# A change to a kernel

A Trainium2 kernel in raw Bass. Each change is traced through the code before it is run; then its result is given, and at the end why.

## The inputs

From the reference program:

~~~python
D_MODEL = 1024
BATCH = 1
SEQ = 512
DEPTH = 2
N_MEM = 256
EPS = 1e-6
D_MIX = D_MODEL
MLA_HEADS = 8
MLA_NOPE = 64
MLA_ROPE = 32
MLA_V = 64
Q_LORA = 256
KV_LORA = 128
ROPE_THETA = 10000.0
Q_BLOCK = 128
MLA_WIDTH = MLA_HEADS * MLA_V
SG_HEADS = 8
SG_WIDTH = D_MIX - MLA_WIDTH
SG_HEAD_DIM = SG_WIDTH // SG_HEADS
CHUNK = 128
MEM_HEADS = 4
MEM_HEAD_DIM = D_MODEL // MEM_HEADS
D_FF = 2816
CONV_W = 3
IN_COLS = Q_LORA + KV_LORA + MLA_ROPE + 2 * SG_WIDTH
kernel_name = "hybrid_mla_gmlp_memory_convffn_encoder"
_drawn_inputs = setup_inputs
def setup_inputs(seed: int = 0) -> dict:
    key = jax.random.key(seed)
    ks = jax.random.split(key, 32)
    def nrm(k, shape, scale):
        return jax.random.normal(k, shape, jnp.float32) * scale
    def gain(k, shape):
        return 1.0 + 0.02 * jax.random.normal(k, shape, jnp.float32)
    L = DEPTH
    x = nrm(ks[0], (BATCH, SEQ, D_MODEL), 1.0)
    mem = nrm(ks[1], (BATCH, N_MEM, D_MODEL), 1.0)
    positions = (jnp.arange(SEQ, dtype=jnp.int32)[None, :]
                 + jax.random.randint(ks[2], (BATCH, 1), 0, 4096, dtype=jnp.int32))
    return {
        "x": x,
        "mem": mem,
        "positions": positions,
        "norm_mix_g": gain(ks[3], (L, D_MODEL)),
        "w_in": nrm(ks[4], (L, D_MODEL, IN_COLS), D_MODEL ** -0.5),
        "q_norm_g": gain(ks[5], (L, Q_LORA)),
        "w_uq": nrm(ks[6], (L, Q_LORA, MLA_HEADS * (MLA_NOPE + MLA_ROPE)), Q_LORA ** -0.5),
        "kv_norm_g": gain(ks[7], (L, KV_LORA)),
        "w_ukv": nrm(ks[8], (L, KV_LORA, MLA_HEADS * (MLA_NOPE + MLA_V)), KV_LORA ** -0.5),
        "sg_ln_g": gain(ks[9], (L, SG_WIDTH)),
        "sg_ln_b": nrm(ks[10], (L, SG_WIDTH), 0.02),
        "sg_w_s": nrm(ks[11], (L, SG_HEADS, CHUNK, CHUNK), 0.5 * CHUNK ** -0.5),
        "sg_b_s": gain(ks[12], (L, SG_HEADS, CHUNK)),
        "out_norm_mla_g": gain(ks[13], (L, MLA_WIDTH)),
        "out_norm_sg_g": gain(ks[14], (L, SG_WIDTH)),
        "w_out": nrm(ks[15], (L, D_MIX, D_MODEL), D_MIX ** -0.5),
        "norm_mem_g": gain(ks[16], (L, D_MODEL)),
        "mem_norm_g": gain(ks[17], (L, D_MODEL)),
        "w_mq": nrm(ks[18], (L, D_MODEL, D_MODEL), D_MODEL ** -0.5),
        "w_mkv": nrm(ks[19], (L, D_MODEL, 2 * D_MODEL), D_MODEL ** -0.5),
        "w_mo": nrm(ks[20], (L, D_MODEL, D_MODEL), D_MODEL ** -0.5),
        "norm_ffn_g": gain(ks[21], (L, D_MODEL)),
        "w_up": nrm(ks[22], (L, D_MODEL, 2 * D_FF), D_MODEL ** -0.5),
        "conv_w": nrm(ks[23], (L, CONV_W, 2 * D_FF), CONV_W ** -0.5),
        "conv_b": nrm(ks[24], (L, 2 * D_FF), 0.02),
        "w_down": nrm(ks[25], (L, D_FF, D_MODEL), D_FF ** -0.5),
        "final_norm_g": gain(ks[26], (D_MODEL,)),
    }
def setup_inputs(seed=0):
    import zlib
    import numpy as np
    out = dict(_drawn_inputs(seed))
    spreads = {}
    factors = {'q_norm_g': 5.062,
     'sg_ln_g': 8.0,
     'sg_ln_b': 8.0,
     'sg_b_s': 4.974,
     'out_norm_mla_g': 3.748,
     'out_norm_sg_g': 3.893,
     'norm_mem_g': 8.0,
     'mem_norm_g': 8.0,
     'norm_ffn_g': 3.752,
     'conv_b': 3.656,
     'final_norm_g': 2.814}
    for name, (base, spread) in spreads.items():
        noise = np.random.default_rng([zlib.crc32(name.encode()), seed]).standard_normal(out[name].shape)
        drawn = base * np.exp(spread * noise) if base else spread * noise
        out[name] = __import__('jax').numpy.asarray(drawn.astype(out[name].dtype))
    for name, factor in factors.items():
        out[name] = (out[name] * factor).astype(out[name].dtype)
    return out
~~~

## The kernel

This version passes the check below. Parts that the changes do not touch are left out, as marked.

~~~python
import numpy as np
from contextlib import ExitStack
import concourse.bass as bass
from concourse import mybir
F32 = mybir.dt.float32
F32R = mybir.dt.float32r
I32 = mybir.dt.int32
ALU = mybir.AluOpType
ACT = mybir.ActivationFunctionType
AXX = mybir.AxisListType.X
P = 128
DEPTH, SEQ, D, N_MEM = 2, 512, 1024, 256
KD = D // P
TT = SEQ // P
EPS = 1e-6
HEADS, NOPE, ROPE, VD = 8, 64, 32, 64
QK = NOPE + ROPE
Q_LORA, KV_LORA = 256, 128
# ... lines 19 to 21 left out
D_FF = 2816
FT = D_FF // P
SCALE = float(QK) ** -0.5
# ... lines 25 to 27 left out
AHEAD = 3
B_LAT = 0
B_U = B_LAT + 4
B_WV = B_U + 4
B_V = B_WV + 2
# ... lines 33 to 43 left out
BLOCKS = B_DN[1] + 10
assert BLOCKS % SPLIT == 0 and BLOCKS % RAW == 0
MIX, NQ, NKV, MLA, MTOK, MEM, FFN = range(7)
NORM_TILES = (8, 2, 1, 4, 8, 8, 8)
# ... lines 48 to 55 stand in the diff
Y0 = tuple(sum(Y_TILES[:m]) for m in range(N_NORMS + 1))
G_MIX, G_Q, G_KV, G_MLA, G_SG, G_MTOK, G_MEM, G_FFN = 0, 8, 10, 11, 15, 19, 27, 35
# ... lines 58 to 60 left out
GAIN = (G_MIX, G_Q, G_KV, G_MLA, G_MTOK, G_MEM, G_FFN)
# ... lines 62 to 68 left out
GATED_STEPS = ((6, 0), (6, 1), (6, 2), (6, 3))
# ... lines 70 to 74 left out
class Signal:
    def __init__(self, ctx, nc, name, per_layer, start=0):
        self.sem = ctx.enter_context(nc.semaphore(name))
        self.per_layer, self.start = per_layer, start
    def at(self, layer, n, later=0):
        return layer * self.per_layer + (n + self.start + later * self.per_layer)
def encoder_program(nc, blocks_d, xT_d, memT_d, pos_d, par_d, ln_d, fin_d, freq_d, out_d):
    with ExitStack() as ctx:
        def sb(name, shape, dt=F32):
            return ctx.enter_context(nc.sbuf_tensor(name, shape, dt))
        def sig(name, per_layer, start=0):
            return Signal(ctx, nc, name, per_layer, start)
# ... lines 87 to 89 left out
        raw = sb("raw", [P, RAW, BLK])
        w_hi = sb("w_hi", [P, SPLIT, BLK], F32R)
# ... lines 92 to 103 stand in the diff
        pt_hi = (arena[:, 16:20, :], h_hi[:, 0:4, :])
# ... lines 105 to 115 left out
        pm_lo = (h_lo[:, 0:2, :], h_lo[:, 2:4, :])
# ... lines 117 to 130 stand in the diff
        lin = work[:, 14:18, :]
        bn = small[:, 0:24].rearrange("p (a b) -> p a b", a=4)
# ... lines 133 to 140 stand in the diff
        ps = [ctx.enter_context(nc.psum_tensor(f"ps{i}", [P, SEQ], F32)) for i in range(8)]
# ... lines 142 to 145 left out
        lo_done = sig("lo_done", BLOCKS)
# ... lines 147 to 150 left out
        const_done = ctx.enter_context(nc.semaphore("const_done"))
        trig_dve = ctx.enter_context(nc.semaphore("trig_dve"))
        trig_act = ctx.enter_context(nc.semaphore("trig_act"))
# ... lines 154 to 161 left out
        ssq_done = sig("ssq_done", len(WIDE))
        nv_done = sig("nv_done", len(WIDE))
        ln_done = sig("ln_done", len(WIDE))
        r0_done = sig("r0_done", len(WIDE))
        y_done = sig("y_done", Y0[-1])
# ... lines 167 to 176 stand in the diff
        vg_done = sig("vg_done", 4)
        vn_done = sig("vn_done", 4)
        svh_done = sig("svh_done", 4)
        svl_done = sig("svl_done", 4)
# ... lines 181 to 184 left out
        vl_done = sig("vl_done", 4)
# ... lines 186 to 199 stand in the diff
        exp_done = sig("exp_done", HEADS * TT)
# ... lines 201 to 235 left out
        fh_done = sig("fh_done", FT)
# ... lines 237 to 243 stand in the diff
        def k_bank(h):
# ... lines 245 to 265 left out
        def _(gp):
            gp.memset(ones[:, :], 1.0).then_inc(const_done, 1)
            gp.memset(ident[:, :], 0.0).then_inc(const_done, 1)
# ... lines 269 to 282 stand in the diff
                                     ALU.subtract).then_inc(lo_done.sem, 1)
                def lows(b0, n):
                    with gp.Fori(0, n // SPLIT) as i:
                        for r in range(SPLIT):
# ... lines 287 to 329 stand in the diff
            act.sem_inc(used.sem, SPLIT)
            for n in range(DEPTH):
# ... lines 332 to 337 left out
            def hi_and_square(l, m, t, x_tiles, later=0):
# ... lines 339 to 344 left out
                if t >= 3:
                    act.wait_ge(add_done.sem, add_done.at(l, ADD0[m] + t - 2, later))
                act.activation(acc if t == 0 else sq[:, (t - 1) % 2, :], x[:, t, :], ACT.Square)\
                    .then_inc(sq_done.sem, 1)
            act.wait_ge(gain_in[0], 16)
# ... lines 350 to 357 stand in the diff
                    act.wait_ge(s.sem, s.at(l, n))
# ... lines 359 to 365 left out
                def ahead(b, i=0, step=0):
                    if b + AHEAD < BLOCKS:
                        split(b + AHEAD, i, step)
                def block_used(b):
                    need(used, b + 1)
                def squares(m, src, ready, acc_t=acc):
                    n = NORM_COLS[m]
                    for t in range(NORM_TILES[m]):
# ... lines 374 to 376 left out
                        if t >= 3:
# ... lines 378 to 390 stand in the diff
                        if t in blocks:
                            ahead(blocks[t])
                        need(y_done, Y0[m] + t + 1)
                        act.activation(dst(t), sq[:, t % 2, 0:n], ACT.Copy,
                                       scale=par[:, GAIN[m] + t:GAIN[m] + t + 1]).then_inc(nhi_done.sem, 1)
                def small_root(i):
                    act.preload_act_table_set("natural_log_exp_and_others")
                    need(s_v, i + 1)
                    act.activation(sm_r, sm_v, ACT.Ln).then_inc(s_ln.sem, 1)
                    need(s_ln, i + 1)
                    act.activation(sm_r, sm_r, ACT.Exp, scale=-0.5).then_inc(s_r0.sem, 1)
# ... lines 402 to 413 left out
                for j in range(2):
                    act.activation(cq_hi[:, j, :], ps[4 + j][:, :], ACT.Copy, scale=par[:, G_Q + j:G_Q + j + 1])\
                        .then_inc(nhi_done.sem, 1)
                    act.activation((acc, sq[:, 0, :])[j], ps[4 + j][:, :], ACT.Square).then_inc(sq_done.sem, 1)
                squares(NKV, lambda t: lat_kv, lambda t: need(lat_done, 1), acc_t=sq[:, 1, :])
# ... lines 419 to 428 stand in the diff
                act.dma_start(ln_gb.rearrange("p a n -> p (a n)"),
# ... lines 430 to 432 left out
                for t in range(TT):
# ... lines 434 to 437 left out
                    act.activation(v_hi[:, t, :], ps[BB[t]][:, :], ACT.Copy).then_inc(vh_done.sem, 1)
                for t in range(TT):
                    act.activation(u[:, t, :], ps[BA[t]][:, :], ACT.Gelu_apprx_tanh, scale=rs_tok[:, t:t + 1])\
# ... lines 441 to 468 stand in the diff
                    if t == 0 and h >= 2:
# ... lines 470 to 486 left out
                def gate_turned(f):
                    need(sg_turned, f + 1)
                    act.activation(h_hi[:, 4 + f, :], ps[2][:, :], ACT.Copy,
                                   scale=par[:, G_SG + f:G_SG + f + 1]).then_inc(sgh_done.sem, 1)
# ... lines 491 to 499 stand in the diff
                for b in range(B_V + 1, B_V + 4):
                    ahead(b)
                for t in range(TT):
# ... lines 503 to 506 left out
                    act.activation(vt[:, t, :], ps[BA[t]][:, :], ACT.Gelu_apprx_tanh, scale=rs_tok[:, t:t + 1])\
                        .then_inc(vg_done.sem, 1)
# ... lines 509 to 524 stand in the diff
                        copy_sums(h - 1)
                    if t == 2 and h in (2, 4, 6):
                        ahead(B_V + 4 + h // 2)
                    if (h, t) == (7, 0):
                        ahead(B_OUT)
                    if t == 3:
# ... lines 531 to 539 stand in the diff
                        g = SPLIT_STEPS.index((h, t))
                        need(vn_done, g + 1)
                        act.activation(sv_hi[:, g, :], vt[:, g, :], ACT.Copy).then_inc(svh_done.sem, 1)
# ... lines 543 to 580 left out
                for b in range(B_MV, B_MV + 4):
# ... lines 582 to 588 stand in the diff
                for g in range(2):
# ... lines 590 to 592 left out
                def mexps(i):
# ... lines 594 to 596 left out
                    act.activation(em[:, i % 4, :], ps[BM[i % 4]][:, 0:N_MEM], ACT.Exp, bias=nmx[:, i % 4:i % 4 + 1],
                                   scale=ms[:, i % TT:i % TT + 1], accum_out=sums[:, i % 4:i % 4 + 1])\
# ... lines 599 to 638 left out
                def up_group(half, r, i, step):
# ... lines 640 to 645 left out
                    for j in range(2):
                        for s in range(2):
# ... lines 648 to 651 left out
                            act.activation(conv[:, bank + 2 * j + s, :], lin[:, 2 * j + s, :], ACT.Identity,
                                           bias=cb, scale=cw).then_inc(tap1.sem, 1)
# ... lines 654 to 662 left out
                for half in range(2):
# ... lines 664 to 673 left out
                    for b in range(B_DN[half], B_DN[half] + 2 * GROUPS[half]):
                        ahead(b)
# ... lines 676 to 682 stand in the diff
                if t >= 3:
                    act.wait_ge(add_done.sem, add_done.at(DEPTH, t - 2))
                act.activation(sq[:, (t - 1) % 2, :], x[:, t, :], ACT.Square).then_inc(sq_done.sem, 1)
            act.preload_act_table_set("natural_log_exp_and_others")
            act.wait_ge(nv_done.sem, nv_done.at(DEPTH, 1))
# ... lines 688 to 691 left out
        def _(dve):
            pos_i = work[64:128, 2, :].bitcast(I32)
            pos, ang, kt, red = work[64:128, 3, :], work[64:128, 4, :], work[64:128, 5, :], work[64:128, 0, :]
            steps = [0]
# ... lines 696 to 707 stand in the diff
            prep(dve.tensor_scalar(kt, ang, float(1 / TWO_PI), freq[64:128, 2:3], ALU.mult, ALU.add))
            prep(dve.tensor_scalar(kt, kt, ROUND, None, ALU.add))
# ... lines 710 to 721 left out
            def low_and_add(l, m, t, later=0):
# ... lines 723 to 725 left out
                dve.scalar_tensor_tensor(out=h_lo[:, t, :], in0=x[:, t, :], scalar=g, in1=h_hi[:, t, :].bitcast(F32),
                                         op0=ALU.mult, op1=ALU.subtract).then_inc(nlo_done.sem, 1)
                if t >= 1:
                    dve.wait_ge(sq_done.sem, sq_done.at(l, TILE0[m] + t + 1, later))
                    if t >= 2:
                        dve.wait_ge(add_done.sem, add_done.at(l, ADD0[m] + t - 1, later))
# ... lines 732 to 739 stand in the diff
                    dve.wait_ge(sq_done.sem, sq_done.at(l, TILE0[m] + t + 1))
                    if t >= 2:
                        dve.wait_ge(add_done.sem, add_done.at(l, ADD0[m] + t - 1))
                    dve.tensor_tensor(acc[:, 0:n], acc[:, 0:n], sq[:, (t - 1) % 2, 0:n], ALU.add)\
                        .then_inc(add_done.sem, 1)
            def layer_tools(l):
                count = [0]
                def need(s, n):
                    dve.wait_ge(s.sem, s.at(l, n))
                def link(ins):
                    count[0] += 1
                    ins.then_inc(dve_step.sem, 1)
                    dve.wait_ge(dve_step.sem, dve_step.at(l, count[0]))
# ... lines 753 to 764 left out
                def apply(m, src, hi, lo):
# ... lines 766 to 771 left out
                    for t in range(NORM_TILES[m]):
# ... lines 773 to 775 left out
                        dve.scalar_tensor_tensor(out=lo(t), in0=sq[:, t % 2, 0:n],
                                                 scalar=par[:, GAIN[m] + t:GAIN[m] + t + 1], in1=hi(t).bitcast(F32),
                                                 op0=ALU.mult, op1=ALU.subtract).then_inc(nlo_done.sem, 1)
                def small_root(i, out=sm_t):
                    need(s_r0, i + 1)
                    link(dve.tensor_tensor(sm_t, sm_r, sm_r, ALU.mult))
# ... lines 782 to 788 stand in the diff
                    need(ssq_tok, TOK[m] + 1)
# ... lines 790 to 793 left out
                dve.tensor_scalar(sm_v, ps[1][:, 0:TT], 1.0 / D, EPS, ALU.mult, ALU.add).then_inc(s_v.sem, 1)
                newton(MIX)
# ... lines 796 to 802 stand in the diff
                    dve.scalar_tensor_tensor(out=cq_lo[:, j, :], in0=ps[4 + j][:, :], scalar=par[:, G_Q + j:G_Q + j + 1],
                                             in1=cq_hi[:, j, :].bitcast(F32), op0=ALU.mult, op1=ALU.subtract)\
                        .then_inc(nlo_done.sem, 1)
# ... lines 806 to 841 stand in the diff
                                      ALU.subtract).then_inc(kl_done.sem, 1)
                def maximum(i, mm, done, scores, minus_scale):
                    c = slice(i % 4, i % 4 + 1)
                    need(mm, i + 1)
                    link(dve.reduce_max(mx[:, c], scores, AXX))
                    dve.tensor_scalar(nmx[:, c], mx[:, c], minus_scale[:, i % TT:i % TT + 1], None, ALU.mult)\
                        .then_inc(done.sem, 1)
                def recip(i):
                    c = slice(i % 4, i % 4 + 1)
# ... lines 851 to 857 stand in the diff
                    dve.reciprocal(hrec[:, c], hsum[:, c]).then_inc(hrec_done.sem, 1)
# ... lines 859 to 900 left out
                for i in range(HEADS * TT):
# ... lines 902 to 914 left out
                    if (h, t) in STAT_STEPS:
# ... lines 916 to 918 left out
# ... lines 919 to 925 stand in the diff
                            need(ln_in, 16)
                        link(dve.tensor_scalar(vt[:, g, :], vt[:, g, :], mv[:, g, 0:1], sm_t[:, g:g + 1],
                                               ALU.subtract, ALU.mult))
                        link(dve.tensor_tensor(vt[:, g, :], vt[:, g, :], ln_gb[:, 0, :], ALU.mult))
                        dve.tensor_tensor(vt[:, g, :], vt[:, g, :], ln_gb[:, 1, :], ALU.add).then_inc(vn_done.sem, 1)
# ... lines 931 to 936 left out
                    if (h, t) == GATED_STEPS[-1]:
                        link(dve.tensor_tensor(sm_t, mv[:, :, 0], mv[:, :, 0], ALU.mult))
# ... lines 939 to 945 stand in the diff
# ... lines 946 to 974 left out
                for g in range(2):
                    for t in range(4 * g, 4 * g + 4):
                        low_and_add(l, MEM, t)
                    for j in range(4):
                        need(kmh_done, 4 * g + j + 1)
                        dve.tensor_tensor(km_lo[:, 4 * g + j, :], ps[(BB, BA)[g][j]][:, 0:N_MEM],
                                          km_hi[:, 4 * g + j, :].bitcast(F32), ALU.subtract).then_inc(kml_done.sem, 1)
# ... lines 982 to 988 stand in the diff
                for g in range(2):
                    for j in range(4):
                        need(qmh_done, 4 * g + j + 1)
                        dve.tensor_tensor(qm_lo[:, 4 * g + j, :], ps[(BA, BB)[g][j]][:, :],
                                          qm_hi[:, 4 * g + j, :].bitcast(F32), ALU.subtract).then_inc(qml_done.sem, 1)
# ... lines 994 to 1070 left out
                for half in range(2):
# ... lines 1072 to 1076 left out
                    for hf in range(2):
                        residual(B_DN[half] + GROUPS[half] * (hf + 1) - 1, ((BA, BB), (BB, BA))[half][hf], 4 * hf)
                        if half == 1 and hf == 0:
# ... lines 1080 to 1086 stand in the diff
            mean_square(MIX, 4)
            newton(MIX)
            for t in range(KD):
                dve.scalar_tensor_tensor(out=conv[:, t, :], in0=x[:, t, :], scalar=mix_g[:, DEPTH * KD + t:DEPTH * KD + t + 1],
                                         in1=rs, op0=ALU.mult, op1=ALU.mult).then_inc(out_done, 1)
        @block.tensor
        def _(pe):
            pe.wait_ge(const_done, 3)
            def layer(l):
                def need(s, n):
                    pe.wait_ge(s.sem, s.at(l, n))
                def block_ready(b, i=0, step=0):
                    pe.wait_ge(lo_done.sem, l * BLOCKS + i * step + (b + 1))
                def product3(out, a_hi, a_lo, b_hi, b_lo, first, last):
                    pe.matmul(out, a_hi, b_hi, start=first, stop=False)
                    pe.matmul(out, a_hi, b_lo, start=False, stop=False)
                    return pe.matmul(out, a_lo, b_hi, start=False, stop=last)
                def sum_squares(m, bank, acc_t=acc):
                    n = NORM_COLS[m]
                    if NORM_TILES[m] > 1:
                        need(add_done, ADD0[m + 1])
                    else:
                        need(sq_done, TILE0[m] + 1)
                    pe.matmul(ps[bank][:, 0:n], ones[:, :], acc_t[:, 0:n], start=True, stop=True)\
                        .then_inc(ssq_done.sem, 1)
                def token_sums(m, bank):
                    need(add_done, ADD0[m + 1])
                    for t in range(TT):
                        last = pe.matmul(ps[bank][:, t:t + 1], acc[:, P * t:P * t + P], ones[:, 0:1], start=True, stop=True)
                    last.then_inc(ssq_tok.sem, 1)
# ... lines 1117 to 1163 left out
                    return lambda k: need(nlo_done, TILE0[m] + k + 1)
# ... lines 1165 to 1178 stand in the diff
                block_ready(B_WV)
# ... lines 1180 to 1188 left out
                def q_proj(h):
# ... lines 1190 to 1201 left out
                    last.then_inc(qp_mm.sem, 1)
                def k_proj(h):
                    b = B_HEAD[h // 2]
# ... lines 1205 to 1211 stand in the diff
                             True, True).then_inc((used if h % 2 else kp_mm).sem, 1)
                def scores(i):
# ... lines 1214 to 1227 stand in the diff
                        need(ptl_done, i - 1)
# ... lines 1229 to 1317 left out
                project_tokens(B_MV, (4, 5), mt_hi, mt_lo, lambda k: None)
# ... lines 1319 to 1325 stand in the diff
                def mscores(i):
# ... lines 1327 to 1342 left out
                def mattend(h):
# ... lines 1344 to 1346 left out
                    for j in range(2):
                        f = 2 * h + j
                        c = slice((f % 4) * P, (f % 4) * P + P)
                        for k in range(MT):
                            at = 2 * k + f // 4
# ... lines 1352 to 1379 left out
                for half in range(2):
# ... lines 1381 to 1394 left out
                    for hf in range(2):
                        need(scaled, 4 * (g0 + GROUPS[half] - 1 + hf))
# ... lines 1397 to 1403 stand in the diff
def _pack(w, c0, width):
    k = w.shape[0] // (2 * P)
    return w[:, c0:c0 + width].reshape(k, 2, P, width).transpose(0, 2, 1, 3).reshape(k, P, 2 * width)
def _weight_blocks(w_in, w_uq, w_ukv, w_s, w_out, w_mkv, w_mq, w_mo, w_up, w_down):
# ... lines 1408 to 1415 stand in the diff
    out[B_WV, :, 0:HEADS * VD] = ukv[:, :, NOPE:].reshape(KV_LORA, HEADS * VD)
# ... lines 1417 to 1433 left out
    for half in range(2):
        for r in range(GROUPS[half]):
            cols = np.concatenate([w_up[:, 256 * g:256 * g + 256], w_up[:, D_FF + 256 * g:D_FF + 256 * g + 256]], 1)
# ... lines 1437 to 1445 left out
def kernel(**inputs):
# ... lines 1447 to 1457 left out
    half = ROPE // 2
# ... lines 1459 to 1466 stand in the diff
        "memT": np.ascontiguousarray(a["mem"][0].T.reshape(KD, P, N_MEM).transpose(1, 0, 2)),
# ... lines 1468 to 1481 left out
~~~

## The check

Each version is built for the chip and then run in the instruction-level simulator with its race detector on. The run must end, and the outputs must be finite and agree with the reference within bounds. A version can fail by a data race, a semaphore race, a deadlock, NaN or inf, wrong values, a read of memory that it has not written, or a refusal by the build. The simulator fills memory that was never written with NaN and refuses most reads of bytes that still belong to an earlier tile.

## Change 1, to the kernel above

~~~diff
--- before.py
+++ after.py
@@ -48,8 +48,8 @@
 NORM_DIM = (D, Q_LORA, KV_LORA, HEADS * VD, D, D, D)
 NORM_COLS = (SEQ, SEQ, SEQ, SEQ, N_MEM, SEQ, SEQ)
 N_NORMS = len(NORM_TILES)
-WIDE = {m: i for i, m in enumerate((MIX, NKV, MLA, MTOK, FFN))}
-TOK = {m: i for i, m in enumerate((MIX, NQ, MEM))}
+WIDE = {m: i for i, m in enumerate((MIX, NKV, NQ, MLA, MTOK, FFN))}
+TOK = {m: i for i, m in enumerate((MIX, MEM))}
 TILE0 = tuple(sum(NORM_TILES[:m]) for m in range(N_NORMS + 1))
 ADD0 = tuple(sum(n - 1 for n in NORM_TILES[:m]) for m in range(N_NORMS + 1))
 Y_TILES = tuple(0 if m in (MIX, NQ, MEM, FFN) else n for m, n in enumerate(NORM_TILES))
@@ -92,12 +92,13 @@
         w_lo = sb("w_lo", [P, SPLIT, BLK], F32R)
         arena = sb("arena", [P, 32, SEQ], F32R)
         work = sb("work", [P, 18, SEQ])
-        trig = sb("trig", [P, 2, SEQ])
+        turn_q = sb("turn_q", [P, 2, SEQ])
         par = sb("par", [P, NPAR])
         mix_g = sb("mix_g", [P, (DEPTH + 1) * KD])
         freq = sb("freq", [P, 4])
         ones = sb("ones", [P, P])
         ident = sb("ident", [P, P])
+        pairs = sb("pairs", [P, P])
         small = sb("small", [P, 96])
         q_hi, q_lo, k_hi, k_lo = (arena[:, 2 * i:2 * i + 2, :] for i in range(4))
         v_hi, v_lo = arena[:, 8:12, :], arena[:, 12:16, :]
@@ -117,14 +118,14 @@
         hid_hi, hid_lo = arena[:, 0:12, :], arena[:, 12:24, :]
         u = work[:, 0:4, :]
         memT = work[:, 0:4, :].rearrange("p a (b n) -> p (a b) n", b=2)
-        lat_kv, key = work[:, 6, :], work[64:96, 7, :]
+        lat_kv, key = work[:, 6, :], work[64:128, 7, :]
         o_mla = work[:, 4:8, :]
         ln_gb = work[:, 6:8, :]
         acc, sq, nv, r0, rs = work[:, 8, :], work[:, 9:11, :], work[:, 11, :], work[:, 12, :], work[:, 13, :]
         nv_kv = work[:, 14, :]
         e = work[:, 8:11, :]
         em = e.rearrange("p a (b n) -> p (a b) n", b=2)
-        rot = work[:, 11:14, :]
+        qf = work[:, 12:14, :]
         vt = work[:, 14:18, :]
         acc_o, sq_o = work[:, 14, :], work[:, 15:17, :]
         conv = work[:, 0:8, :]
@@ -133,8 +134,8 @@
         mv = small[:, 24:32].rearrange("p (a b) -> p a b", a=4)
         sm_v, sm_r, sm_t = small[:, 32:36], small[:, 36:40], small[:, 40:44]
         mx, nmx, sums, rin = small[:, 44:48], small[:, 48:52], small[:, 52:56], small[:, 56:60]
+        low_score = small[:, 64:68]
         rs_tok = small[:, 60:64]
-        qs, nqs = small[:, 64:68], small[:, 68:72]
         rsum = work[0:64, 11, :]
         hsum, hrec = small[:, 80:88], small[:, 88:96]
         ms, nms = small[:, 72:76], small[:, 76:80]
@@ -167,10 +168,11 @@
         nhi_done = sig("nhi_done", TILE0[-1])
         nlo_done = sig("nlo_done", TILE0[-1])
         ssq_tok = sig("ssq_tok", len(TOK))
-        s_v = sig("s_v", 5)
-        s_ln = sig("s_ln", 5)
-        s_r0 = sig("s_r0", 5)
+        s_v = sig("s_v", 4)
+        s_ln = sig("s_ln", 4)
+        s_r0 = sig("s_r0", 4)
         lat_done = sig("lat_done", 2)
+        key_turned = sig("key_turned", 1)
         kpe_ready = sig("kpe_ready", 1)
         kpe_hi = sig("kpe_hi", 2)
         u_done = sig("u_done", 4)
@@ -186,14 +188,10 @@
         qp_mm = sig("qp_mm", HEADS)
         kp_mm = sig("kp_mm", HEADS // 2)
         qh_done = sig("qh_done", HEADS)
-        pe_copied = sig("pe_copied", 2 * HEADS)
+        qf_done = sig("qf_done", HEADS)
         ql_done = sig("ql_done", HEADS)
-        roped = sig("roped", HEADS)
         kh_done = sig("kh_done", HEADS)
         kl_done = sig("kl_done", HEADS)
-        peh_done = sig("peh_done", HEADS)
-        pel_done = sig("pel_done", HEADS)
-        pool_step = sig("pool_step", 2 * HEADS)
         mrecip_done = sig("mrecip_done", MEM_HEADS * TT)
         score_mm = sig("score_mm", HEADS * TT)
         nmax_done = sig("nmax_done", HEADS * TT)
@@ -237,7 +235,7 @@
         fl_done = sig("fl_done", FT)
         dve_passed = ctx.enter_context(nc.semaphore("dve_passed"))
         pe_passed = ctx.enter_context(nc.semaphore("pe_passed"))
-        N_STEP = 114
+        N_STEP = 77
         dve_step = sig("dve_step", N_STEP)
         def q_bank(h):
             return (4, 6)[h] if h < 2 else 4
@@ -269,14 +267,15 @@
             gp.wait_ge(const_done, 2)
             gp.affine_select(out=ident[:, :], in_=ident[:, :], compare_op=ALU.not_equal, fill=1.0, base=0,
                              pattern=[[-1, P]], channel_multiplier=1).then_inc(const_done, 1)
+            gp.memset(pairs[:, :], 0.0).then_inc(const_done, 1)
+            gp.memset(turn_q[0:64, 0, :], 1.0).then_inc(const_done, 1)
+            gp.wait_ge(const_done, 5)
+            for r in (64, 96):
+                for c in (64, 96):
+                    gp.tensor_copy(pairs[r:r + 32, c:c + 32], ident[r:r + 32, r:r + 32]).then_inc(const_done, 1)
             def layer(l):
                 def need(s, n):
                     gp.wait_ge(s.sem, s.at(l, n))
-                steps = [0]
-                def link(ins):
-                    steps[0] += 1
-                    ins.then_inc(pool_step.sem, 1)
-                    need(pool_step, steps[0])
                 def low(b, i=0, step=0):
                     gp.wait_ge(hi_done.sem, l * BLOCKS + i * step + (b + 1))
                     gp.tensor_tensor(w_lo[:, b % SPLIT, :], raw[:, b % RAW, :], w_hi[:, b % SPLIT, :].bitcast(F32),
@@ -287,43 +286,29 @@
                             low(b0 + r, i, SPLIT)
                     for r in range(n // SPLIT * SPLIT, n):
                         low(b0 + r)
-                def rotate(h):
-                    need(pe_copied, 2 * h + 2)
-                    link(gp.tensor_tensor(rot[64:96, 1, :], rot[64:96, 1, :], trig[64:96, 1, :], ALU.mult))
-                    link(gp.tensor_tensor(rot[64:96, 2, :], rot[64:96, 0, :], trig[64:96, 0, :], ALU.mult))
-                    gp.tensor_tensor(rot[64:96, 2, :], rot[64:96, 2, :], rot[64:96, 1, :], ALU.add)\
-                        .then_inc(roped.sem, 1)
-                def rotated_low(h):
-                    need(peh_done, h + 1)
-                    gp.tensor_tensor(q_lo[64:96, h % 2, :], rot[64:96, 2, :], q_hi[64:96, h % 2, :].bitcast(F32),
-                                     ALU.subtract).then_inc(pel_done.sem, 1)
+                def query_low(h):
+                    need(qh_done, h + 1)
+                    gp.tensor_tensor(q_lo[:, h % 2, :], qf[:, h % 2, :], q_hi[:, h % 2, :].bitcast(F32),
+                                     ALU.subtract).then_inc(ql_done.sem, 1)
                 def gate_low(t):
                     need(svh_done, t + 1)
                     gp.tensor_tensor(sv_lo[:, t, :], vt[:, t, :], sv_hi[:, t, :].bitcast(F32), ALU.subtract)\
                         .then_inc(svl_done.sem, 1)
                 lows(0, B_V + AHEAD)
-                need(lo_done, B_V + AHEAD)
                 for h in range(2):
-                    rotate(h)
-                    rotated_low(h)
-                need(pel_done, 2)
+                    query_low(h)
                 for b in range(B_V + AHEAD, B_V + 7):
                     low(b)
                 for h in range(HEADS):
                     if h % 2 == 1:
                         low(B_V + 7 + h // 2)
                     if h + 2 < HEADS:
-                        need(lo_done, B_V + 7 + (h + 1) // 2)
-                        rotate(h + 2)
+                        query_low(h + 2)
                         if h in (2, 3):
-                            need(roped, h + 3)
                             gate_low(2 * h - 4)
                             gate_low(2 * h - 3)
-                            need(svl_done, 2 * h - 2)
-                        rotated_low(h + 2)
-                        need(pel_done, h + 3)
                 lows(B_OUT + 3, BLOCKS - (B_OUT + 3))
-            with gp.Fori(0, DEPTH) as l:
+            for l in range(DEPTH):
                 layer(l)
         @block.scalar
         def _(act):
@@ -350,8 +335,7 @@
             for t in range(EARLY):
                 hi_and_square(0, MIX, t, t + 1 - 8)
             act.wait_ge(trig_dve, 1)
-            act.activation(trig[64:96, 1, :], work[64:96, 0, :], ACT.Sin).then_inc(trig_act, 1)
-            act.activation(trig[64:96, 0, :], work[96:128, 0, :], ACT.Sin).then_inc(trig_act, 1)
+            act.activation(turn_q[64:128, 0, :], work[64:128, 0, :], ACT.Sin).then_inc(trig_act, 1)
             act.wait_ge(gain_in[1], 16 * DEPTH)
             def layer(l):
                 def need(s, n):
@@ -378,13 +362,13 @@
                             need(add_done, ADD0[m] + t - 2)
                         dst = acc_t if t == 0 else sq[:, (t - 1) % 2, :]
                         act.activation(dst[:, 0:n], src(t), ACT.Square).then_inc(sq_done.sem, 1)
-                def root(m, v=nv):
+                def root(m, v=nv, r=r0):
                     n = NORM_COLS[m]
                     act.preload_act_table_set("natural_log_exp_and_others")
                     need(nv_done, WIDE[m] + 1)
-                    act.activation(r0[:, 0:n], v[:, 0:n], ACT.Ln).then_inc(ln_done.sem, 1)
+                    act.activation(r[:, 0:n], v[:, 0:n], ACT.Ln).then_inc(ln_done.sem, 1)
                     need(ln_done, WIDE[m] + 1)
-                    act.activation(r0[:, 0:n], r0[:, 0:n], ACT.Exp, scale=-0.5).then_inc(r0_done.sem, 1)
+                    act.activation(r[:, 0:n], r[:, 0:n], ACT.Exp, scale=-0.5).then_inc(r0_done.sem, 1)
                 def his(m, dst, blocks={}):
                     n = NORM_COLS[m]
                     for t in range(NORM_TILES[m]):
@@ -419,10 +403,10 @@
                 ahead(B_U)
                 need(kpe_ready, 1)
                 for p in range(2):
-                    act.activation(k_hi[64:96, p, :], rot[64:96, 2, :], ACT.Copy).then_inc(kpe_hi.sem, 1)
+                    act.activation(k_hi[64:128, p, :], ps[7][64:128, :], ACT.Copy).then_inc(kpe_hi.sem, 1)
                 ahead(B_U + 1)
-                small_root(1)
                 root(NKV, nv_kv)
+                root(NQ, nv, acc)
                 his(NKV, lambda t: ckv_hi[:, t, :])
                 ahead(B_U + 2)
                 need(nlo_done, TILE0[NKV] + 1)
@@ -441,28 +425,20 @@
                         .then_inc(u_done.sem, 1)
                 ahead(B_HEAD[0])
                 def q_part(h):
-                    need(qp_mm, h + 1)
-                    act.activation(q_hi[0:64, h % 2, :], ps[q_bank(h)][0:64, :], ACT.Copy).then_inc(qh_done.sem, 1)
-                    if h > 0:
-                        need(pel_done, h)
-                    for k in range(2):
-                        act.activation(rot[64:96, k, :], ps[q_bank(h)][64 + 32 * k:96 + 32 * k, :], ACT.Copy)\
-                            .then_inc(pe_copied.sem, 1)
+                    need(qf_done, h + 1)
+                    act.activation(q_hi[:, h % 2, :], qf[:, h % 2, :], ACT.Copy).then_inc(qh_done.sem, 1)
                 def k_part(h):
                     if h % 2 == 0:
                         need(kp_mm, h // 2 + 1)
                     else:
                         block_used(B_HEAD[h // 2])
                     act.activation(k_hi[0:64, h % 2, :], ps[k_bank(h)][0:64, :], ACT.Copy).then_inc(kh_done.sem, 1)
-                def rotated(h):
-                    need(roped, h + 1)
-                    act.activation(q_hi[64:96, h % 2, :], rot[64:96, 2, :], ACT.Copy).then_inc(peh_done.sem, 1)
                 def exps(i):
                     need(nmax_done, i + 1)
                     if i >= 3:
                         need(turned, i - 2)
-                    act.activation(e[:, i % 3, :], ps[6 + i % 2][:, :], ACT.Exp, bias=nmx[:, i % 4:i % 4 + 1],
-                                   scale=qs[:, i % TT:i % TT + 1], accum_out=hsum[:, i % 8:i % 8 + 1]).then_inc(exp_done.sem, 1)
+                    act.activation(e[:, i % 3, :], ps[6 + i % 2][:, :], ACT.Exp, bias=low_score[:, i % 4:i % 4 + 1],
+                                   scale=-1.0, accum_out=hsum[:, i % 8:i % 8 + 1]).then_inc(exp_done.sem, 1)
                 def turned_hi(i):
                     need(turned, i + 1)
                     h, t = divmod(i, TT)
@@ -491,9 +467,7 @@
                 for h in range(2):
                     q_part(h)
                     k_part(h)
-                    if h == 1:
-                        ahead(B_V)
-                    rotated(h)
+                ahead(B_V)
                 act.preload_act_table_set("natural_log_exp_and_others")
                 exps(0)
                 exps(1)
@@ -509,16 +483,13 @@
                 act.preload_act_table_set("natural_log_exp_and_others")
                 for i in range(HEADS * TT):
                     h, t = divmod(i, TT)
-                    if t == 0 and 1 <= h and h + 1 < HEADS:
-                        rotated(h + 1)
                     if i + 2 < HEADS * TT:
                         exps(i + 2)
                     turned_hi(i)
                     if t == 0 and h == 0:
                         ahead(B_HEAD[1])
-                    if t == 1:
-                        if h + 2 < HEADS:
-                            q_part(h + 2)
+                    if t == 2 and h + 2 < HEADS:
+                        q_part(h + 2)
                     if (h, t) in SQUARE_STEPS:
                         square_output(SQUARE_STEPS.index((h, t)))
                     if t == 2 and h >= 1:
@@ -531,9 +502,9 @@
                         if h + 2 < HEADS:
                             k_part(h + 2)
                     if (h, t) == STAT_STEPS[-1]:
+                        small_root(1)
+                    if (h, t) == GATED_STEPS[-1]:
                         small_root(2)
-                    if (h, t) == GATED_STEPS[-1]:
-                        small_root(3)
                     if (h, t) == (7, 2):
                         gate_turned(0)
                     if (h, t) in SPLIT_STEPS:
@@ -582,7 +553,7 @@
                     ahead(b)
                 values(0)
                 ahead(B_MV + 4)
-                small_root(4)
+                small_root(3)
                 for b in range(B_MV + 5, B_MV + 8):
                     ahead(b)
                 values(1)
@@ -676,7 +647,7 @@
                         if half == 1 and b == B_DN[1] + GROUPS[1]:
                             for t in range(EARLY):
                                 hi_and_square(l, MIX, t, 24 + t + 1, later=1)
-            with act.Fori(0, DEPTH) as l:
+            for l in range(DEPTH):
                 layer(l)
             for t in range(EARLY, KD):
                 act.wait_ge(x_ready.sem, x_ready.at(DEPTH, t + 1 - 8))
@@ -696,12 +667,12 @@
             def prep(ins):
                 steps[0] += 1
                 ins.then_inc(const_done, 1)
-                dve.wait_ge(const_done, 3 + steps[0])
+                dve.wait_ge(const_done, 9 + steps[0])
             def first_tiles(n):
                 dve.wait_ge(x_in[n], 16)
                 dve.sem_inc(x_ready.sem, 2)
             dve.wait_ge(const_in, 32)
-            dve.wait_ge(const_done, 3)
+            dve.wait_ge(const_done, 9)
             first_tiles(0)
             prep(dve.tensor_copy(pos, pos_i))
             prep(dve.tensor_scalar(ang, pos, freq[64:128, 0:1], None, ALU.mult))
@@ -732,8 +703,8 @@
                     dve.tensor_tensor(acc, acc, sq[:, (t - 1) % 2, :], ALU.add).then_inc(add_done.sem, 1)
             for t in range(EARLY):
                 low_and_add(0, MIX, t)
-            dve.wait_ge(trig_act, 2)
-            prep(dve.tensor_scalar(trig[64:96, 1, :], trig[64:96, 1, :], freq[64:96, 1:2], None, ALU.mult))
+            dve.wait_ge(trig_act, 1)
+            prep(dve.tensor_scalar(turn_q[64:128, 0, :], turn_q[64:128, 0, :], freq[64:128, 1:2], None, ALU.mult))
             def adds(l, m, first=1):
                 n = NORM_COLS[m]
                 for t in range(first, NORM_TILES[m]):
@@ -782,7 +753,6 @@
                     link(dve.scalar_tensor_tensor(out=sm_t, in0=sm_t, scalar=-0.5, in1=sm_v, op0=ALU.mult, op1=ALU.mult))
                     link(dve.scalar_tensor_tensor(out=out, in0=sm_t, scalar=1.5, in1=sm_r, op0=ALU.add, op1=ALU.mult))
                 return need, link, mean_square, newton, apply, small_root, count
-            half_turn = [(i + 16) % 32 for i in range(32)]
             def layer(l):
                 need, link, mean_square, newton, apply, small_root, count = layer_tools(l)
                 def token_sums(m):
@@ -796,7 +766,7 @@
                 small_root(0, rs_tok)
                 need(used, B_LAT + 4)
                 dve.tensor_tensor(lat_kv, ps[6][:, :], rs, ALU.mult).then_inc(lat_done.sem, 1)
-                dve.tensor_tensor(key, ps[7][64:96, :], rs[64:96, :], ALU.mult).then_inc(lat_done.sem, 1)
+                dve.tensor_tensor(key, ps[7][64:128, :], rs[64:128, :], ALU.mult).then_inc(lat_done.sem, 1)
                 for j in range(2):
                     need(nhi_done, TILE0[NQ] + j + 1)
                     need(sq_done, TILE0[NQ] + j + 1)
@@ -806,36 +776,34 @@
                 adds(l, NQ)
                 need(lat_done, 2)
                 dve.sem_inc(dve_passed, 1)
-                link(dve.stream_shuffle(rot[64:96, 1, :], key, half_turn))
-                link(dve.tensor_tensor(rot[64:96, 1, :], rot[64:96, 1, :], trig[64:96, 1, :], ALU.mult))
-                link(dve.tensor_tensor(rot[64:96, 2, :], key, trig[64:96, 0, :], ALU.mult))
-                dve.tensor_tensor(rot[64:96, 2, :], rot[64:96, 2, :], rot[64:96, 1, :], ALU.add)\
-                    .then_inc(kpe_ready.sem, 1)
-                link(dve.tensor_tensor(qs, rs_tok, rs_tok, ALU.mult))
-                token_sums(NQ)
-                link(dve.scalar_tensor_tensor(out=sm_v, in0=ps[4][:, 0:TT], scalar=1.0 / Q_LORA, in1=qs,
-                                              op0=ALU.mult, op1=ALU.mult))
-                dve.tensor_scalar(sm_v, sm_v, EPS, None, ALU.add).then_inc(s_v.sem, 1)
+                dve.tensor_tensor(key, key, turn_q[64:128, 0, :], ALU.mult).then_inc(key_turned.sem, 1)
+                link(dve.tensor_scalar(nv, nv, EPS / SCALE ** 2, None, ALU.mult))
                 mean_square(NKV, 5, nv_kv)
+                need(ssq_done, WIDE[NQ] + 1)
+                dve.scalar_tensor_tensor(out=nv, in0=ps[4][:, :], scalar=1.0 / (Q_LORA * SCALE ** 2), in1=nv,
+                                         op0=ALU.mult, op1=ALU.add).then_inc(nv_done.sem, 1)
                 for p in range(2):
                     need(kpe_hi, p + 1)
-                    link(dve.tensor_tensor(k_lo[64:96, p, :], rot[64:96, 2, :], k_hi[64:96, p, :].bitcast(F32),
+                    link(dve.tensor_tensor(k_lo[64:128, p, :], ps[7][64:128, :], k_hi[64:128, p, :].bitcast(F32),
                                            ALU.subtract))
-                small_root(1)
-                link(dve.scalar_tensor_tensor(out=qs, in0=sm_t, scalar=SCALE, in1=rs_tok, op0=ALU.mult, op1=ALU.mult))
-                link(dve.tensor_scalar(nqs, qs, -1.0, None, ALU.mult))
                 newton(NKV, nv_kv)
                 apply(NKV, lambda t: lat_kv, lambda t: ckv_hi[:, t, :], lambda t: ckv_lo[:, t, :])
+                need(r0_done, WIDE[NQ] + 1)
+                link(dve.tensor_tensor(rs, acc, acc, ALU.mult))
+                link(dve.scalar_tensor_tensor(out=rs, in0=rs, scalar=0.5, in1=nv, op0=ALU.mult, op1=ALU.mult))
+                link(dve.scalar_tensor_tensor(out=rs, in0=rs, scalar=-1.5, in1=acc, op0=ALU.add, op1=ALU.mult))
+                link(dve.tensor_tensor(turn_q[:, 1, :], turn_q[:, 0, :], rs, ALU.mult))
                 for t in range(TT):
                     need(vh_done, t + 1)
                     dve.tensor_tensor(v_lo[:, t, :],
                                       ps[BB[t]][:, :], v_hi[:, t, :].bitcast(F32), ALU.subtract)\
                         .then_inc(vl_done.sem, 1)
                 def q_part(h):
-                    need(qh_done, h + 1)
-                    need(pe_copied, 2 * h + 2)
-                    dve.tensor_tensor(q_lo[0:64, h % 2, :], ps[q_bank(h)][0:64, :], q_hi[0:64, h % 2, :].bitcast(F32),
-                                      ALU.subtract).then_inc(ql_done.sem, 1)
+                    need(qp_mm, h + 1)
+                    if h >= 2:
+                        need(ql_done, h - 1)
+                    dve.tensor_tensor(qf[:, h % 2, :], ps[q_bank(h)][:, :], turn_q[:, 1, :], ALU.mult)\
+                        .then_inc(qf_done.sem, 1)
                 def k_part(h):
                     need(kh_done, h + 1)
                     dve.tensor_tensor(k_lo[0:64, h % 2, :], ps[k_bank(h)][0:64, :], k_hi[0:64, h % 2, :].bitcast(F32),
@@ -851,7 +819,9 @@
                     need(mexp_done, i + 1)
                     dve.reciprocal(rin[:, c], sums[:, c]).then_inc(mrecip_done.sem, 1)
                 def amax(i):
-                    maximum(i, score_mm, nmax_done, ps[6 + i % 2][:, :], nqs)
+                    need(score_mm, i + 1)
+                    dve.tensor_reduce(low_score[:, i % 4:i % 4 + 1], ps[6 + i % 2][:, :], AXX, ALU.min)\
+                        .then_inc(nmax_done.sem, 1)
                 def recip_sums(h):
                     need(exp_done, TT * h + TT)
                     c = slice(4 * (h % 2), 4 * (h % 2) + 4)
@@ -919,7 +889,7 @@
                         if c == TT - 1:
                             dve.tensor_scalar(sm_v, mv[:, :, 1], EPS, None, ALU.add).then_inc(s_v.sem, 1)
                     if (h, t) == NORM_STEPS[0]:
-                        small_root(2)
+                        small_root(1)
                     if (h, t) in NORM_STEPS:
                         g = NORM_STEPS.index((h, t))
                         if g == 0:
@@ -939,7 +909,7 @@
                         dve.scalar_tensor_tensor(out=sm_v, in0=sm_t, scalar=EPS, in1=mv[:, :, 1], op0=ALU.add,
                                                  op1=ALU.add).then_inc(s_v.sem, 1)
                     if (h, t) == (7, 0):
-                        small_root(3)
+                        small_root(2)
                         for c in range(TT):
                             dve.tensor_scalar(u[:, c, :], u[:, c, :], sm_t[:, c:c + 1], None, ALU.mult)\
                                 .then_inc(sg_normed.sem, 1)
@@ -982,7 +952,7 @@
                 values_lo(0)
                 token_sums(MEM)
                 dve.tensor_scalar(sm_v, ps[0][:, 0:TT], 1.0 / D, EPS, ALU.mult, ALU.add).then_inc(s_v.sem, 1)
-                small_root(4)
+                small_root(3)
                 link(dve.tensor_scalar(ms, sm_t, MEM_SCALE, None, ALU.mult))
                 link(dve.tensor_scalar(nms, sm_t, -MEM_SCALE, None, ALU.mult))
                 values_lo(1)
@@ -1080,7 +1050,7 @@
                             for t in range(EARLY):
                                 low_and_add(l, MIX, t, later=1)
                 assert count[0] == N_STEP, count[0]
-            with dve.Fori(0, DEPTH) as l:
+            for l in range(DEPTH):
                 layer(l)
             need, link, mean_square, newton, apply, small_root, count = layer_tools(DEPTH)
             adds(DEPTH, MIX, EARLY)
@@ -1165,14 +1135,16 @@
                 def latent_sums():
                     need(lat_done, 2)
                     need(nlo_done, TILE0[NQ] + 2)
-                    token_sums(NQ, 4)
+                    need(key_turned, 1)
+                    pe.matmul(ps[7][:, :], pairs[64:128, :], key, start=True, stop=True).then_inc(kpe_ready.sem, 1)
                     sum_squares(NKV, 5, acc_t=sq[:, 1, :])
+                    sum_squares(NQ, 4)
                 def mixers_norm():
                     need(x_ready, 0)
                     sum_squares(MIX, 0)
                     token_sums(MIX, 1)
                 project(B_LAT, BB, h_hi, h_lo, normed(MIX),
-                        cols=[slice(0, 128), slice(128, 256), slice(256, 384), slice(320, 416)],
+                        cols=[slice(0, 128), slice(128, 256), slice(256, 384), slice(320, 448)],
                         between=mixers_norm)
                 need(s_v, 1)
                 project_tokens(B_U, BA, h_hi, h_lo, lambda k: None, between=latent_sums)
@@ -1205,7 +1177,7 @@
                     wh, wl = halves(b, BLK)
                     c = slice(4 * P + (h % 2) * NOPE, 4 * P + (h % 2) * NOPE + NOPE)
                     if h >= 2:
-                        need(ql_done, h + 1)
+                        need(qf_done, h + 1)
                     else:
                         need(vl_done, 2 * h + 2)
                     product3(ps[k_bank(h)][0:NOPE, :], wh[:, 0, c], wl[:, 0, c], ckv_hi[:, 0, :], ckv_lo[:, 0, :],
@@ -1214,14 +1186,14 @@
                     h, t = divmod(i, TT)
                     if t == 0:
                         need(kl_done, h + 1)
-                        need(pel_done, h + 1)
+                        need(ql_done, h + 1)
                     if i == 0:
                         need(kl_done, 2)
                     if i >= 2:
                         need(exp_done, i - 1)
                     c = slice(P * t, P * t + P)
-                    product3(ps[6 + i % 2][:, :], q_hi[0:QK, h % 2, c], q_lo[0:QK, h % 2, c],
-                             k_hi[0:QK, h % 2, :], k_lo[0:QK, h % 2, :], True, True).then_inc(score_mm.sem, 1)
+                    product3(ps[6 + i % 2][:, :], q_hi[:, h % 2, c], q_lo[:, h % 2, c],
+                             k_hi[:, h % 2, :], k_lo[:, h % 2, :], True, True).then_inc(score_mm.sem, 1)
                 def turn(i):
                     need(exp_done, i + 1)
                     if i >= 2:
@@ -1319,7 +1291,7 @@
                 need(kml_done, 8)
                 token_sums(MEM, 0)
                 project_tokens(B_MV + 4, (6, 7), mt_hi, mt_lo, lambda k: None)
-                need(s_v, 5)
+                need(s_v, 4)
                 project(B_MQ, BA, h_hi, h_lo, normed(MEM), tile_mm=mq_mm)
                 need(vml_done, 4)
                 project(B_MQ + 4, BB, h_hi, h_lo, lambda k: None, tile_mm=mq_mm)
@@ -1397,7 +1369,7 @@
                         project(B_DN[half] + GROUPS[half] * hf, ((BA, BB), (BB, BA))[half][hf], hid_hi, hid_lo,
                                 (lambda k: need(fl_done, 2 * g0 + k + 1)) if hf == 0 else (lambda k: None),
                                 blocks=GROUPS[half])
-            with pe.Fori(0, DEPTH) as l:
+            for l in range(DEPTH):
                 layer(l)
             pe.wait_ge(add_done.sem, add_done.at(DEPTH, KD - 1))
             pe.matmul(ps[4][:, :], ones[:, :], acc, start=True, stop=True).then_inc(ssq_done.sem, 1)
@@ -1408,8 +1380,11 @@
     out = np.zeros((BLOCKS, P, BLK), np.float32)
     c3 = Q_LORA + KV_LORA + ROPE
     for k in range(2):
-        out[B_LAT:B_LAT + 4, :, 512 * k:512 * k + c3] = \
-            w_in[:, 0:c3].reshape(4, 2, P, c3)[:, k]
+        w = w_in[:, 0:c3].reshape(4, 2, P, c3)[:, k]
+        at = 512 * k + c3
+        out[B_LAT:B_LAT + 4, :, 512 * k:at] = w
+        out[B_LAT:B_LAT + 4, :, at:at + ROPE // 2] = w[:, :, c3 - ROPE // 2:]
+        out[B_LAT:B_LAT + 4, :, at + ROPE // 2:at + ROPE] = w[:, :, c3 - ROPE:c3 - ROPE // 2]
     out[B_U:B_U + 4] = _pack(w_in, c3, SG)
     out[B_V:B_V + 4] = _pack(w_in, c3 + SG, SG)
     ukv = w_ukv.reshape(KV_LORA, HEADS, NOPE + VD)
@@ -1459,8 +1434,9 @@
     inv = np.float32(10000.0) ** (-np.arange(half, dtype=np.float32) / np.float32(half))
     freq = np.zeros((P, 4), np.float32)
     freq[64:, 0] = np.tile(inv, 4)
-    freq[64:80, 1], freq[80:96, 1] = -1.0, 1.0
-    freq[96:, 2], freq[96:, 3] = 0.25, np.pi / 2
+    freq[64:, 1] = 1.0
+    freq[96:112, 1] = -1.0
+    freq[64:96, 2], freq[64:96, 3] = 0.25, np.pi / 2
     arrays = {
         "blocks": blocks,
         "xT": np.ascontiguousarray(a["x"][0].T.reshape(KD, P, SEQ).transpose(1, 0, 2)),
~~~

### Trace

1. The hunks, in order.
- `WIDE` gains NQ (MIX 0, NKV 1, NQ 2); `TOK` loses it.
- `turn_q` replaces `trig`; `pairs` [128,128] is new.
- `key` widens to partitions 64:128; `qf = work[:, 12:14]` lies over `r0` and `rs`.
- `low_score` takes `small[:, 64:68]`.
- `s_v`, `s_ln`, `s_r0` count 4; `key_turned` and `qf_done` are new; five signals go.
- `N_STEP` becomes 77.
- GpSimd: two memsets, four copies, `query_low` in place of the rotation, a Python layer loop.
- ScalarE: one Sin; `root` takes `r`; `k_hi` copied from `ps[7]`; `q_part` reads `qf`; `exps` uses `low_score`; roots renumbered.
- VectorE: `const_done` base 9; key turned in place; NQ norm; `k_lo` from `ps[7]`; `q_part` writes `qf`; `amax` takes a minimum.
- TensorE: a `pairs` matmul into `ps[7]`; `sum_squares(NQ, 4)`; columns 320:448; scores over 128 rows.
- Host: swapped rope columns, new `freq`.

2. `const_done`. GpSimd increments: `ones` 1, `ident` 2, `affine_select` 3, two memsets 5, four copies 9. The copies stand behind `gp.wait_ge(const_done, 5)`, which needs all five earlier increments, so `ident` and the zeroed `pairs` are complete. VectorE waits for 9 before its first `prep`, so counts above 9 are its own. TensorE keeps `pe.wait_ge(const_done, 3)`, and two more increments now follow `affine_select` with no wait. Can a memset supply the third? The Trainium skill, GPSIMD Engine Reference, has every core serve each instruction in queue order and completion need all eight cores, which points to `affine_select` finishing first. `pairs` reaches TensorE through `need(key_turned, 1)`, raised by VectorE after its wait for 9.

3. Counts. Links removed: three in the key rotation, `qs`, `sm_v`, three in `small_root(1)`, `qs` and `nqs`, which makes 10, and 32 from `maximum` in `amax`: 42. Links added: one on `nv`, three on `rs`, one on `turn_q`: 5. 114 − 42 + 5 = 77, equal to `N_STEP`. `s_v` is raised at MIX, statistics, gate and MEM: 4, and `need(s_v, 4)` names the last. `ssq_done`, `nv_done`, `ln_done` and `r0_done` are raised in the order NKV, NQ on their engines, matching `WIDE`.

4. Operands and first writes. `turn_q[0:64, 0]` is set to 1.0 by GpSimd and `turn_q[64:128, 0]` by the Sin; `turn_q[:, 1]` is written by the last new link before any `q_part`. Each new two-input VectorE instruction has at most one PSUM input, and its SBUF inputs start on one partition (64 for `key` and `turn_q`, 0 for the rest). GpSimd touches only SBUF. The `pairs` matmul has both operands at partitions 64:128, K = 64, M = 128, N = 512: one bank. SBUF grows by 512 bytes per partition.

5. Values. Rows 64:96 carry the quarter turn (`freq[64:96, 3] = pi/2`), so cosine; rows 96:128 carry sine with sign −1 on 96:112. The host puts the swapped key at columns 416:448 of each half, which `slice(320, 448)` sends to rows 96:128. `pairs` adds the two groups of 32 rows into both, so both hold the rotated key. The packing of `w_uq` is left out. The chain gives `rs = (0.5·acc²·nv − 1.5)·acc`, the negative of the refined root, so scores s are negated; `exp(−s + min s)` equals exp(true − max). Whether `newton(MIX)` leaves `nv` intact is decided in lines left out.

6. Bank 7, the write. VectorE reads `ps[7][64:128]` for `key` and raises `lat_done` to 2. `latent_sums` begins with `need(lat_done, 2)` and `need(key_turned, 1)`, so the matmul overwrites the bank after that read and reads the turned key. `work[:, 7]` is later filled by the `ln_gb` DMA, which ScalarE issues after `need(kpe_ready, 1)`, the completion of that matmul.

7. Bank 7, the readers. ScalarE, layer 0:
`need(kpe_ready, 1)`, then for p = 0, 1
`act.activation(k_hi[64:128, p, :], ps[7][64:128, :], ACT.Copy).then_inc(kpe_hi.sem, 1)`.
VectorE: `need(kpe_hi, p + 1)`, then
`dve.tensor_tensor(k_lo[64:128, p, :], ps[7][64:128, :], ...)`.
Trip p = 0 waits for `kpe_hi` ≥ 1, which the first copy meets. The second copy has no wait in front of it and reads the same bank, quadrants 2 and 3. Trip p = 1 waits for 2 and is behind both copies. Before the change both engines read `rot`, in SBUF, where two readers are harmless.

8. Does an earlier VectorE wait already cover the second copy? Between `key_turned` and the loop stand the link on `nv`, `mean_square(NKV, 5, nv_kv)` and `need(ssq_done, WIDE[NQ] + 1)`. The body of `mean_square` is left out, but its sum comes from `sum_squares(NKV, 5)`, which waits for `sq_done` at `TILE0[NKV] + 1`, a square issued by ScalarE before the copies. `sum_squares(NQ, 4)` waits for `add_done` from VectorE itself. The first ScalarE signal after the copies that the printed VectorE lines can depend on is `r0_done`, for `newton(NKV)`, which stands after the loop. So the VectorE read of trip 0 and the ScalarE read of copy 1 are unordered, and both are released when copy 0 finishes. The Trainium skill, PSUM — Partial Sum Buffer, states that two engines on one bank and quadrant collide, a ScalarE read against a VectorE read included. The kernel guards such pairs elsewhere: `need(sq_done, TILE0[NQ] + j + 1)` precedes the `cq_lo` read of `ps[4 + j]`. Here the guard is missing, in both layers (`kpe_hi` ≥ 3 in layer 1).

9. Aliases. `root(NQ, nv, acc)` writes `acc` after `nv_done` 3, which follows the matmul that read `acc`. `qf` overwrites `r0` and `rs` after the linked chain that last reads `rs`. For h ≥ 2, `need(ql_done, h - 1)` covers GpSimd's read of slot h % 2, and through `qh_done` ScalarE's read too.

10. Attention loop. ScalarE rewrites `q_hi` slot 0 for h = 2 at i = 2. At i = 1 it issued `exps(3)` behind `nmax_done` 4, hence `score_mm` 4, the last scores of head 0. For head 5, `q_part(7)` at i = 22 follows `exps(23)` and `nmax_done` 24. `q_lo` follows through `qh_done`. `low_score` column i % 4 is rewritten by `amax(i + 4)`, whose scores wait for `exp_done` i + 3. Banks 6 and 7 pass from `score_mm` to `nmax_done` to `exp_done` in a chain. The GpSimd waits on `lo_done`, `pel_done`, `roped` and `svl_done` are removed. The waits inside `q_proj` and the place of VectorE's `q_part` are left out.

11. Forecast. Counts, operands, aliases and the printed arithmetic hold. The one fault is the unordered pair of reads of `ps[7][64:128]` in steps 7 and 8. The missing order is present on every schedule and is met in layer 0 before attention, ahead of anything the unseen lines of steps 5 and 10 could bring. The run is expected to stop on a PSUM bank conflict; a pass needs the detector to overlook two readers of one bank.

Verdict before the run: it fails with a data race (chance of passing: 17 in 100).

### Result

The version failed with a data race.

~~~text
PsumBankConflict: PSUM bank conflict (core 0): DVE READ(ps7) and the earlier Activation READ(ps7) both use PSUM bank 7, partitions 64-95, and nothing orders them: the earlier instruction is Activation instruction #42 and engine DVE is only synchronized with Activation instructions through #41.
Prior Instruction I-421 : ACT Activation out=[dt.float32r@arena_set+1051136:[[16384, 64], [1, 512]]] in=[dt.float32@ps7_set+32768:[[512, 64], [1, 512]], 0, 1, 0] func=ActivationFunctionType.Copy  update:S[kpe_hi]++1
Current Instruction I-3379 : DVE TensorTensor wait:S[kpe_hi]>=1 out=[dt.float32r@arena_set+1051648:[[16384, 64], [1, 512]]] in=[dt.float32@ps7_set+32768:[[512, 64], [1, 512]], dt.float32@arena_set+1050624:[[16384, 64], [1, 512]]] op=AluOpType.subtract  update:S[dve_step]++1
~~~

## Trying a fix

Steps 7 and 8 found this: Activation instruction #42 is the second `kpe_hi` copy, and VectorE's subtraction, synchronized only through #41, reads bank 7 beside it. The repair must put both copies before the first subtraction, so both trips wait for `kpe_hi` count 2.

~~~diff
--- before.py
+++ after.py
@@ -784,5 +784,5 @@
                                          op0=ALU.mult, op1=ALU.add).then_inc(nv_done.sem, 1)
                 for p in range(2):
-                    need(kpe_hi, p + 1)
+                    need(kpe_hi, 2)
                     link(dve.tensor_tensor(k_lo[64:128, p, :], ps[7][64:128, :], k_hi[64:128, p, :].bitcast(F32),
                                            ALU.subtract))
~~~

With the wait at 2 in each layer (4 in layer 1), both ScalarE reads of `ps[7]` end before VectorE's first read. The copies wait only for `kpe_ready`, raised by TensorE, so no cycle arises, and `N_STEP` keeps its count because no link is added. The next use of bank 7 likely follows `nlo_done` of NKV, behind the loop. What remains is a second fault in the left-out lines of `newton`, `q_proj` or the `w_uq` packing. Chance of passing: 82 in 100.

The patched version passed the check.

The pass confirms that `need(kpe_hi, 2)` cures the reported fault: both copies finish before the first `k_lo` subtraction reads `ps[7]`, in each layer. It gives up only the overlap of the second copy with that read, which the fault itself was, and no part of the change. The remark on the next use of bank 7 rests on left-out lines. The patched version was not run on a chip.

## Why change 1 failed

The rule comes from the Trainium skill, PSUM — Partial Sum Buffer: two engines that access one bank and 32-partition quadrant at the same time collide, a read against a read included. Before the change the same per-trip wait was enough, because both engines read `rot[64:96, 2, :]` in SBUF, which that rule does not cover.

A chip could be harmed (not run): once the first copy ends, nothing orders the second copy against the read by the first `k_lo` subtraction, and the page reports that colliding readers raise `PSUM_COLLISION`, status 1004, and mostly get wrong data.

The trace in hindsight. Steps 7 and 8 decided it and hold. Step 4's list of start partitions is wrong for `k_hi` in the `k_lo` subtraction and for `rs` in the product of `ps[7]` and `rs`: both start at partition 64, not 0, which does no harm because each is the only SBUF input of its instruction. Step 8 inferred the waits of `mean_square` from left-out lines; the message confirms that they do not cover the second copy. Steps 5 and 10 left open the `w_uq` packing, `nv` after `newton(MIX)` and the waits in `q_proj`; the patched version keeps those lines and passes, so the check finds no fault there. Step 2's `pe.wait_ge(const_done, 3)` also stands in the patched version, and the check accepts it. Step 11's doubt is settled: the detector reports two readers of one bank.

To carry over. When a change moves a value that two engines use from SBUF into PSUM, recheck every wait between them: any two accesses by different engines to one bank and quadrant, two reads included, must be ordered one way or the other. A wait that counts only the copy whose result is used does not order the copies behind it.
